# A change to a kernel

A Trainium2 kernel in Tile. Each change is traced through the code before it is run; then its result is given, and at the end why.

## The inputs

From the reference program:

~~~python
D_MODEL = 1024
BATCH = 1
SEQ = 512
DEPTH = 1
HEAD_DIM = 64
FOX_HEADS = 4
FOX_W = FOX_HEADS * HEAD_DIM
CONV_W = 256
CONV_K = 3
MLSTM_HEADS = 4
MLSTM_W = MLSTM_HEADS * HEAD_DIM
MLSTM_CHUNK = 64
SWA_Q_HEADS = 8
SWA_KV_HEADS = 2
SWA_W = SWA_Q_HEADS * HEAD_DIM
SWA_KV_W = SWA_KV_HEADS * HEAD_DIM
WINDOW = 128
Q_BLOCK = 128
REL_BUCKETS = 32
REL_MAX_DIST = 128
N_BRANCH = 4
D_FF = -(-8 * D_MODEL // (3 * 256)) * 256
EPS = 1e-6
SPLIT_SIZES = (FOX_W, FOX_W, FOX_W, FOX_HEADS,
               CONV_W, CONV_W, CONV_W,
               MLSTM_W, MLSTM_W, MLSTM_W, MLSTM_HEADS, MLSTM_HEADS, MLSTM_W,
               SWA_W, SWA_KV_W, SWA_KV_W,
               N_BRANCH * D_MODEL)
IN_COLS = sum(SPLIT_SIZES)
kernel_name = 'hybrid_fox_conv_mlstm_swa_block'
_drawn_inputs = setup_inputs
def setup_inputs(seed: int = 0) -> dict:
    key = jax.random.key(seed)
    ks = jax.random.split(key, 24)
    def nrm(k, shape, scale):
        return jax.random.normal(k, shape, jnp.float32) * scale
    return {
        'x': nrm(ks[0], (BATCH, SEQ, D_MODEL), 1.0),
        'rel_bias': nrm(ks[1], (REL_BUCKETS, SWA_Q_HEADS), 0.5),
        'attn_norm': 1.0 + nrm(ks[2], (DEPTH, D_MODEL), 0.05),
        'w_in': nrm(ks[3], (DEPTH, D_MODEL, IN_COLS), D_MODEL ** -0.5),
        'fox_f_bias': 3.0 + nrm(ks[4], (DEPTH, FOX_HEADS), 1.0),
        'fox_q_gain': 1.0 + nrm(ks[5], (DEPTH, HEAD_DIM), 0.05),
        'fox_k_gain': 1.0 + nrm(ks[6], (DEPTH, HEAD_DIM), 0.05),
        'conv_w': nrm(ks[7], (DEPTH, CONV_K, CONV_W), CONV_K ** -0.5),
        'mlstm_i_bias': nrm(ks[8], (DEPTH, MLSTM_HEADS), 0.1),
        'mlstm_f_bias': 4.0 + nrm(ks[9], (DEPTH, MLSTM_HEADS), 1.0),
        'mlstm_h_gain': 1.0 + nrm(ks[10], (DEPTH, MLSTM_W), 0.05),
        'swa_q_gain': 1.0 + nrm(ks[11], (DEPTH, HEAD_DIM), 0.05),
        'swa_k_gain': 1.0 + nrm(ks[12], (DEPTH, HEAD_DIM), 0.05),
        'swa_sinks': nrm(ks[13], (DEPTH, SWA_Q_HEADS), 1.0),
        'w_fox_out': nrm(ks[14], (DEPTH, FOX_W, D_MODEL), FOX_W ** -0.5),
        'w_conv_out': nrm(ks[15], (DEPTH, CONV_W, D_MODEL), CONV_W ** -0.5),
        'w_mlstm_out': nrm(ks[16], (DEPTH, MLSTM_W, D_MODEL), MLSTM_W ** -0.5),
        'w_swa_out': nrm(ks[17], (DEPTH, SWA_W, D_MODEL), SWA_W ** -0.5),
        'w_merge_out': nrm(ks[18], (DEPTH, D_MODEL, D_MODEL), D_MODEL ** -0.5),
        'ffn_norm': 1.0 + nrm(ks[19], (DEPTH, D_MODEL), 0.05),
        'w_gate': nrm(ks[20], (DEPTH, D_MODEL, D_FF), D_MODEL ** -0.5),
        'w_up': nrm(ks[21], (DEPTH, D_MODEL, D_FF), D_MODEL ** -0.5),
        'w_down': nrm(ks[22], (DEPTH, D_FF, D_MODEL), D_FF ** -0.5),
    }
def setup_inputs(seed=0):
    import zlib
    import numpy as np
    out = dict(_drawn_inputs(seed))
    spreads = {}
    factors = {'fox_q_gain': 7.141,
     'fox_k_gain': 7.031,
     'mlstm_i_bias': 64.0,
     'mlstm_h_gain': 4.112,
     'swa_q_gain': 8.0,
     'swa_k_gain': 8.0,
     'swa_sinks': 200.0,
     'rel_bias': 3.178}
    for name, (base, spread) in spreads.items():
        noise = np.random.default_rng([zlib.crc32(name.encode()), seed]).standard_normal(out[name].shape)
        drawn = base * np.exp(spread * noise) if base else spread * noise
        out[name] = __import__('jax').numpy.asarray(drawn.astype(out[name].dtype))
    for name, factor in factors.items():
        out[name] = (out[name] * factor).astype(out[name].dtype)
    return out
~~~

## The kernel

This version passes the check below. Parts that the changes do not touch are left out, as marked.

~~~python
from contextlib import ExitStack
import concourse.bass as bass
import concourse.tile as tile
from concourse import mybir
from concourse.masks import make_identity
from concourse._compat import with_exitstack
F32 = mybir.dt.float32
F32R = mybir.dt.float32r
BF16 = mybir.dt.bfloat16
AF = mybir.ActivationFunctionType
ALU = mybir.AluOpType
PSUM = bass.MemoryType.PSUM
DRAM = bass.MemoryType.DRAM
P = 128
D = 1024
NT = 512
NB = NT // P
KO = D // P
HD = 64
DFF = 2816
FB = DFF // P
EPS = 1e-6
NEG = -1.0e30
BIG = 3.0e38
LW = 384
FOX_H, ML_H, SWA_H, SWA_KV = 4, 4, 8, 2
NV = 396
C_AN, C_FN, C_FQ, C_FK, C_SQ, C_SK, C_HG, C_CW, C_GB = 0, 8, 16, 17, 18, 19, 20, 22, 28
N_COL = 29
TUNE = {
    "n_s": 58, "n_wk": 11, "w_raw": 4, "w_buf": 4, "w_ahead": 4, "mm": 4,
    "norm_lag": 18, "fox_p": 6, "fox_t": 4, "fox_v": 6, "swa_p": 10, "swa_t": 3, "swa_v": 5, "swa_d": 0,
    "ml_p": 4, "ml_v": 3, "ml_n": 8, "warm": 7, "xn_0": 3, "xn_p": 3,
}
@with_exitstack
def kernel_body(
    ctx: ExitStack,
    tc: tile.TileContext,
    xT: bass.AP,
    cols: bass.AP,
    sinks: bass.AP,
    rel_bias: bass.AP,
    onehot: bass.AP,
    w_tok: bass.AP,
    w_str: bass.AP,
    outT: bass.AP,
):
    nc = tc.nc
    const = ctx.enter_context(tc.tile_pool(name="const", bufs=1))
    big = ctx.enter_context(tc.tile_pool(name="big", bufs=1))
    psum = ctx.enter_context(tc.tile_pool(name="psum", bufs=1, space=PSUM))
    dram = ctx.enter_context(tc.tile_pool(name="dram", bufs=1, space=DRAM))
    N_S, N_WK = TUNE["n_s"], TUNE["n_wk"]
    W_RAW, W_BUF, W_AHEAD = TUNE["w_raw"], TUNE["w_buf"], TUNE["w_ahead"]
    def s_tile(name, dt=F32):
        return big.tile([P, NT], dt, tag="s", name=name, bufs=N_S)
    def wk(name, dt=F32):
        return big.tile([P, NT], dt, tag="wk", name=name, bufs=N_WK)
    def ps_mm(name):
        return psum.tile([P, NT], F32, tag="mm", name=name, bufs=TUNE["mm"])
    def ps_at(name):
        return psum.tile([P, NT], F32, tag="at", name=name, bufs=8 - TUNE["mm"])
    def small(name, n):
        return big.tile([P, n], F32, tag=f"sm{n}", name=name, bufs=4)
    nc.scalar.preload_act_table_set("natural_log_exp_and_others")
    col = const.tile([P, N_COL], F32, name="col")
    xc, wr = [], []
    for ko in range(KO):
        xc.append(wk(f"xc{ko}"))
        nc.sync.dma_start(xc[ko], xT[ko * P:(ko + 1) * P, :])
        if ko % 2 == 0:
            wr.append(big.tile([P, 2 * NV], F32, tag="wraw", name=f"wnr{ko}", bufs=W_RAW))
# ... lines 73 to 78 left out
    ident = const.tile([P, P], F32, name="ident")
    make_identity(nc, ident)
    ident_bf = const.tile([P, P], BF16, name="ident_bf")
    nc.gpsimd.tensor_copy(ident_bf, ident)
    ones = const.tile([P, 2], F32, name="ones")
    nc.gpsimd.memset(ones, 1.0)
    ones_r = const.tile([P, P], F32R, name="ones_r")
    nc.gpsimd.memset(ones_r.bitcast(F32), 1.0)
    blk = const.tile([P, P], F32R, name="blk")
# ... lines 88 to 90 left out
    mask_f = const.tile([P, P], F32, name="mask_f")
# ... lines 92 to 96 left out
    mask_bf = const.tile([P, P], BF16, name="mask_bf")
    nc.gpsimd.tensor_copy(mask_bf, mask_f)
    qgain = const.tile([P, 2], F32, name="qgain")
    nc.gpsimd.tensor_scalar(qgain[:, 0:1], col[:, C_FQ:C_FQ + 1], HD ** -0.5, None, op0=ALU.mult)
    nc.gpsimd.tensor_scalar(qgain[:, 1:2], col[:, C_SQ:C_SQ + 1], HD ** -0.5, None, op0=ALU.mult)
    def nc_table(name):
        tc.keep_in_program_order(nc.scalar.preload_act_table_set(name))
    def mm3(out, a, b, start, stop):
        nc.tensor.matmul(out, a[0], b[0], start=start, stop=False)
        nc.tensor.matmul(out, a[0], b[1], start=False, stop=False)
        nc.tensor.matmul(out, a[1], b[0], start=False, stop=stop)
    def split(hi, lo, src):
        nc.scalar.copy(hi, src)
        nc.vector.tensor_tensor(lo, src, hi.bitcast(F32), op=ALU.subtract)
    def scaled_split(hi, lo, src, scale):
        nc.scalar.activation(hi, src, AF.Copy, scale=scale)
        nc.vector.scalar_tensor_tensor(
            lo, src, scale, hi.bitcast(F32), op0=ALU.mult, op1=ALU.subtract)
    def rsqrt(v, out, y0, t):
        nc.scalar.activation(t, v, AF.Ln)
        nc.scalar.activation(y0, t, AF.Exp, scale=-0.5)
        nc.scalar.activation(t, y0, AF.Square)
        nc.vector.scalar_tensor_tensor(t, t, -0.5, v, op0=ALU.mult, op1=ALU.mult)
        nc.vector.scalar_tensor_tensor(out, t, 1.5, y0, op0=ALU.add, op1=ALU.mult)
    n_w = w_str.shape[0]
    stream = {"raw": 0, "split": 0, "raws": [], "ready": []}
    def w_load():
        i = stream["raw"]
        if i < n_w:
            stream["raw"] = i + 1
            raw = big.tile([P, 2 * NT], F32, tag="wraw", name=f"wr{i}", bufs=W_RAW)
            nc.sync.dma_start(raw, w_str[i])
            stream["raws"].append(raw)
    def w_split():
        i = stream["split"]
        if i >= n_w:
            return
        stream["split"] = i + 1
        while stream["raw"] <= min(i + W_RAW - 1, n_w - 1):
            w_load()
        hi = big.tile([P, 2 * NT], F32R, tag="whi", name=f"wh{i}", bufs=W_BUF)
        lo = big.tile([P, 2 * NT], F32R, tag="wlo", name=f"wl{i}", bufs=W_BUF)
        split(hi, lo, stream["raws"][i])
        for h in (slice(0, NT), slice(NT, 2 * NT)):
            stream["ready"].append((hi[:, h], lo[:, h]))
    def w_take():
        while len(stream["ready"]) <= W_AHEAD and stream["split"] < n_w:
            w_split()
        return stream["ready"].pop(0)
    def w_blk(w, j, n=P):
        return w[0][:, j * n:(j + 1) * n], w[1][:, j * n:(j + 1) * n]
    background, deferred = [], []
    pace = {"period": 4, "count": 0}
    def later(steps, fn):
        deferred.append([steps, fn])
    def bg():
        while background:
            try:
                next(background[0])
                return
            except StopIteration:
                background.pop(0)
    def tick():
        for d in deferred:
            d[0] -= 1
        due = [d for d in deferred if d[0] <= 0]
        for d in due:
            deferred.remove(d)
            d[1]()
        pace["count"] += 1
        if pace["count"] >= pace["period"] and not deferred:
            pace["count"] = 0
            bg()
    def flush(keep=0):
        while deferred:
            deferred.pop(0)[1]()
        while len(background) > keep:
            bg()
    warm = const.tile([P, NT], BF16, name="warm")
    nc.vector.memset(warm, 0.0)
    pw = ps_mm("warm_ps")
    for _ in range(TUNE["warm"]):
        nc.tensor.matmul(pw, warm[:, 0:P], warm, start=True, stop=True)
    xg = []
    ssq = wk("ssq")
    ps_n = [ps_at(f"psn{t}") for t in range(NB)]
    for ko in range(KO):
        g = col[:, C_AN + ko:C_AN + ko + 1]
        xh, xl = s_tile(f"xh{ko}", F32R), s_tile(f"xl{ko}", F32R)
        scaled_split(xh, xl, xc[ko], g)
        xg.append((xh, xl))
        half = slice((ko % 2) * NV, (ko % 2) * NV + NV)
        if ko % 2 == 0:
            wnh = big.tile([P, 2 * NV], F32R, tag="whi", name=f"wnh{ko}", bufs=W_BUF)
            wnl = big.tile([P, 2 * NV], F32R, tag="wlo", name=f"wnl{ko}", bufs=W_BUF)
            if ko:
                split(wnh, wnl, wr[ko // 2])
        if ko < 2:
            split(wnh[:, half], wnl[:, half], wr[0][:, half])
        wh, wl = wnh[:, half], wnl[:, half]
        for t in range(NB):
            tb = slice(t * P, (t + 1) * P)
            mm3(ps_n[t][:, 0:NV], (xh[:, tb], xl[:, tb]), (wh, wl), ko == 0, ko == KO - 1)
        if ko == 0:
            nc.scalar.activation(ssq, xc[ko], AF.Square)
        else:
            sq = wk(f"xsq{ko}")
            nc.scalar.activation(sq, xc[ko], AF.Square)
            nc.gpsimd.tensor_tensor(ssq, ssq, sq, op=ALU.add)
    rb_ = s_tile("r_b")
    epsv = s_tile("epsv")
    rcol = const.tile([P, NB], F32, name="rcol")
    def norm_rows(ssq, r_out, epsv_out, tag):
        pv = ps_mm(f"pv_{tag}")
        h, l = wk(f"sh_{tag}", F32R), wk(f"sl_{tag}", F32R)
        nc.vector.tensor_copy(h, ssq)
        nc.vector.tensor_tensor(l, ssq, h.bitcast(F32), op=ALU.subtract)
        nc.tensor.matmul(pv, ones_r, h, start=True, stop=False)
        nc.tensor.matmul(pv, ones_r, l, start=False, stop=True)
        v = wk(f"v_{tag}")
        nc.vector.tensor_scalar(v, pv, 1.0 / D, EPS, op0=ALU.mult, op1=ALU.add)
        if epsv_out is not None:
            nc.vector.tensor_scalar(epsv_out, v, EPS, None, op0=ALU.mult)
        rsqrt(v, r_out, wk(f"y0_{tag}"), wk(f"t_{tag}"))
    pc = ps_mm("pc")
    pcv = pc[:, 0:2 * NB].rearrange("p (t c) -> p t c", c=2)
    for t in range(NB):
        nc.tensor.matmul(pcv[:, t, :], ssq[:, t * P:(t + 1) * P], ones[:, 0:2], start=True, stop=True)
    vc, yc, tcl = small("vc", 4), small("yc", 4), small("tcl", 4)
    nc.vector.tensor_scalar(vc, pcv[:, :, 0], 1.0 / D, EPS, op0=ALU.mult, op1=ALU.add)
    rsqrt(vc, rcol, yc, tcl)
    norm_rows(ssq, rb_, epsv, "a")
    snk = const.tile([P, SWA_H], F32, name="snk")
    nc.sync.dma_start(snk, bass.AP(sinks.tensor, sinks.offset, [[0, P], [1, SWA_H]]))
    rb = const.tile([33, SWA_H], F32, name="rb")
    nc.gpsimd.memset(rb, NEG)
    nc.sync.dma_start(rb[0:32, :], rel_bias)
    oh = const.tile([33, LW], F32, name="oh")
    nc.sync.dma_start(oh, onehot)
    nsnk = const.tile([P, SWA_H], F32, name="nsnk")
    nc.gpsimd.tensor_scalar(nsnk, snk, -1.0, None, op0=ALU.mult)
    vf = [s_tile(f"vf{t}", F32R) for t in range(NB)]
    vs2 = [s_tile(f"vs{i}", F32R) for i in range(2)]
    vs = [vs2[t // 2][:, (t % 2) * 256:(t % 2) * 256 + 256] for t in range(NB)]
    gc = wk("gc")
    nc.gpsimd.memset(gc[:, 0:NB * 96], 0.0)
    gcv = gc[:, 0:NB * 96].rearrange("p (t g) -> p t g", g=96)
    for t in range(NB):
        r1 = rcol[:, t:t + 1]
        for v, c0, n in ((vf[t], 0, FOX_H), (vs[t], 256, SWA_KV)):
            vv = v.rearrange("p (h u d) -> p h u d", h=n, u=2)
            src = ps_n[t][:, c0:c0 + n * HD].rearrange("p (h d) -> p h d", h=n)
            scaled_split(vv[:, :, 0, :], vv[:, :, 1, :], src, r1)
        gdst = gcv[:, t, :].rearrange("p (a b) -> p a b", b=32)[:, :, 0:4]
        nc.vector.tensor_scalar(
            gdst, ps_n[t][:, 384:396].rearrange("p (a b) -> p a b", b=4), r1, None, op0=ALU.mult)
    d_rows = dram.tile([12, NT], F32, name="d_rows")
    acol = const.tile([P, NB, 4], F32, name="acol")
    negc, negm, gexp = [], [], []
    def bcast_row(name, row, part=P):
        t = s_tile(name)
        nc.scalar.dma_start(t, bass.AP(d_rows.tensor, d_rows.offset + row * NT, [[0, P], [1, NT]]))
        return t
    def gate_rows():
        yield
        pg = ps_at("pg")
# ... lines 263 to 273 left out
        on = wk("g_on")
# ... lines 275 to 284 left out
        nc.vector.tensor_copy(ai[32:36], u[64:68])
        nc.vector.tensor_tensor(ai[32:36], ai[32:36], c[32:36], op=ALU.subtract)
        m = wk("g_m")
        nc.vector.tensor_tensor_scan(m[32:36], on[32:36], ai[32:36], 0.0, op0=ALU.mult, op1=ALU.max)
        nc.vector.tensor_tensor(u[32:36], c[32:36], m[32:36], op=ALU.add)
        nc.scalar.activation(u[32:36], u[32:36], AF.Exp, scale=-1.0)
        nc.scalar.dma_start(d_rows[8:12], u[32:36])
        nc.vector.tensor_scalar(m[32:36], m[32:36], -1.0, None, op0=ALU.mult)
        nc.scalar.dma_start(d_rows[4:8], m[32:36])
        yield
        pa = ps_at("pa")
        for t in range(NB):
            nc.tensor.transpose(pa[:, t * 64:(t + 1) * 64], ai[0:64, t * P:(t + 1) * P], ident[0:64, 0:64])
        nc.vector.tensor_copy(acol, pa[:, 0:256].rearrange("p (t c) -> p t c", c=64)[:, :, 32:36])
        yield
    def ml_rows():
        for hh in range(ML_H):
            negm.append(bcast_row(f"negm{hh}", 4 + hh))
        for p in range(2):
            t = s_tile(f"gexp{p}")
            for j in range(2):
                nc.scalar.dma_start(
                    t[j * HD:(j + 1) * HD],
                    bass.AP(d_rows.tensor, d_rows.offset + (8 + 2 * p + j) * NT, [[0, HD], [1, NT]]))
            gexp.append(t)
    d_line = dram.tile([P, SWA_H, LW], F32, name="d_line")
    biasw = []
    def swa_bias_line():
        pl = ps_at("pl")
        nc.tensor.matmul(pl[0:SWA_H, 0:LW], rb, oh, start=True, stop=True)
        ln = wk("ln")
        nc.vector.tensor_copy(ln[0:SWA_H, 0:LW], pl[0:SWA_H, 0:LW])
        src = ln[0:SWA_H, 0:LW]
        src = bass.AP(src.tensor, src.offset, [src.ap[0], [0, P], [1, LW]])
        nc.scalar.dma_start(d_line.rearrange("p h w -> h p w"), src)
        yield
    def swa_bias_load():
        for i in range(4):
            t = s_tile(f"bw{i}")
            nc.scalar.dma_start(
                t.rearrange("p (h k) -> p h k", h=2),
                bass.AP(d_line.tensor, d_line.offset + 127 + 2 * i * LW,
                        [[SWA_H * LW - 1, P], [LW, 2], [1, 256]]))
            biasw.append(t)
    xn = []
    def normed_input(ko):
        t = wk(f"xs{ko}")
        nc.sync.dma_start(t, xT[ko * P:(ko + 1) * P, :])
        nc.gpsimd.tensor_tensor(t, t, rb_, op=ALU.mult)
        h, l = s_tile(f"xnh{ko}", F32R), s_tile(f"xnl{ko}", F32R)
        scaled_split(h, l, t, col[:, C_AN + ko:C_AN + ko + 1])
        xn.append((h, l))
    def proj(name, moving=None):
        ps = ps_mm(name)
        mv = moving or xn
        for ko in range(KO):
            if ko % 4 == 0:
                w = w_take()
            mm3(ps, w_blk(w, ko % 4), mv[ko], ko == 0, ko == KO - 1)
            tick()
        return ps
    def q_stack(name, src, scale=1.0):
        out = []
        for j in range(2):
            own, oth = slice(j * HD, j * HD + HD), slice(HD - j * HD, P - j * HD)
            t = s_tile(f"{name}q{j}", F32R)
            if scale == 1.0:
                split(t[own], t[oth], src[own])
            else:
                scaled_split(t[own], t[oth], src[own], scale)
            out.append(t)
        return out
    def k_stack(name, src):
        out = []
        for j in range(2):
            own, oth = slice(j * HD, j * HD + HD), slice(HD - j * HD, P - j * HD)
            a, b = s_tile(f"{name}a{j}", F32R), s_tile(f"{name}b{j}", F32R)
            nc.scalar.copy(a[own], src[own])
            nc.vector.tensor_copy(a[oth], a.bitcast(F32)[own])
            nc.vector.tensor_tensor(b[own], src[own], a.bitcast(F32)[own], op=ALU.subtract)
            nc.vector.tensor_copy(b[oth], b.bitcast(F32)[own])
            out.append((a, b))
        return out
    def head_normed(name, ps, gain, eps, then):
        qg, sq = s_tile(f"{name}g"), s_tile(f"{name}s")
        nc.scalar.activation(sq, ps, AF.Square)
        nc.scalar.activation(qg, ps, AF.Copy, scale=gain)
        s2 = sum_split(name, sq)
        later(TUNE["norm_lag"], lambda: head_normed_rest(name, qg, sq, s2, eps, then))
    def sum_split(name, sq):
        h, l = s_tile(f"{name}u", F32R), s_tile(f"{name}w", F32R)
        nc.vector.tensor_copy(h, sq)
        nc.gpsimd.tensor_tensor(l, sq, h.bitcast(F32), op=ALU.subtract)
        return h, l
    def head_sums(pm, s2):
        nc.tensor.matmul(pm, blk, s2[0], start=True, stop=False)
        nc.tensor.matmul(pm, blk, s2[1], start=False, stop=True)
    def head_normed_rest(name, qg, sq, s2, eps, then):
        pm = ps_at(f"{name}m")
        head_sums(pm, s2)
        v, y0 = wk(f"{name}v"), wk(f"{name}y")
        if eps is None:
            nc.vector.tensor_scalar(v, pm, 1.0 / HD, EPS, op0=ALU.mult, op1=ALU.add)
        else:
            nc.vector.scalar_tensor_tensor(v, pm, 1.0 / HD, eps, op0=ALU.mult, op1=ALU.add)
        rsqrt(v, sq, y0, sq)
        nc.gpsimd.tensor_tensor(qg, qg, sq, op=ALU.mult)
        then(qg)
    y = {}
    def pt_split(name, src, n):
        h, l = wk(f"{name}h", F32R), wk(f"{name}l", F32R)
        split(h[:, 0:n], l[:, 0:n], src)
        return h, l
    def staged(items, *stages):
        for i in range(len(items) + max(lag for lag, _ in stages)):
            for lag, fn in reversed(stages):
                if 0 <= i - lag < len(items):
                    fn(*items[i - lag])
            yield
# ... lines 404 to 422 left out
        def transposes(h, b):
            c0, n = b * P, NT - b * P
            pt = ps_at(f"ft{h}_{b}")
            for qt in range(b, NB):
                nc.tensor.transpose(
                    pt[:, (qt - b) * P:(qt - b + 1) * P], prob[h, qt][:, c0:c0 + P], ident)
            trans[h, b] = pt_split(f"fx{h}_{b}", pt[:, 0:n], n)
# ... lines 430 to 449 left out
    def swa_attention():
        ysw = []
        for g in range(SWA_KV):
            t = [big.tile([P, 2, NT], F32R, tag="ysw", name=f"ys{n}{g}", bufs=4) for n in "hl"]
# ... lines 454 to 456 left out
        def keys(b):
            return (0, 1) if b == 0 else ((b - 1) * P, 2)
# ... lines 459 to 495 left out
        def transposes(b, g):
            pp = prob.pop((b, g))
            for kk in range(keys(b)[1]):
                pt = ps_at(f"sx{b}_{g}_{kk}")
                for e in range(4):
                    c0 = (e % 2) * 256 + kk * P
                    nc.tensor.transpose(pt[:, e * P:(e + 1) * P], pp[e // 2][:, c0:c0 + P], ident)
                trans[b, g, kk] = pt_split(f"sy{b}_{g}_{kk}", pt, NT)
        def values(b, g):
            k0, nk = keys(b)
            po = ps_at(f"so{b}_{g}")
            for kk in range(nk):
                vv = vs[k0 // P + kk][:, g * P:(g + 1) * P]
                th = trans.pop((b, g, kk))
                nc.tensor.matmul(po, vv, th[0], start=kk == 0, stop=False)
                nc.tensor.matmul(po, vv, th[1], start=False, stop=kk == nk - 1)
            tmp, ys = wk(f"sv{b}_{g}"), wk(f"sw{b}_{g}")
            nc.scalar.copy(tmp[0:HD], po[HD:P])
            pov, tmv = (t.rearrange("p (i j t) -> p i j t", i=2, j=2) for t in (po, tmp))
            ysv = ys[:, 0:256].rearrange("p (i t) -> p i t", i=2)
            for j in range(2):
                nc.vector.tensor_tensor(ysv[j * HD:(j + 1) * HD], pov[0:HD, :, j, :], tmv[0:HD, :, j, :], op=ALU.add)
            yh, yl = ysw[g]
            tb = slice(b * P, (b + 1) * P)
            split(yh[:, :, tb], yl[:, :, tb], ysv)
        items = [(b, g) for b in range(NB) for g in range(SWA_KV)]
        yield from staged(items, (0, scores), (TUNE["swa_t"], transposes), (TUNE["swa_v"], values))
    def ml_attention(pair):
        weights, outs, hs = {}, {}, {}
        def scores(h, b):
            q2, (ka, kb) = mq[h // 2][h % 2], mk[h // 2][h % 2]
            c0, n = b * P, NT - b * P
            ps = ps_at(f"ms{h}_{b}")
            nc.tensor.matmul(ps[:, 0:n], ka[:, c0:c0 + P], q2[:, c0:NT], start=True, stop=False)
            nc.tensor.matmul(ps[:, 0:n], kb[:, c0:c0 + P], q2[:, c0:NT], start=False, stop=True)
            e = wk(f"me{h}_{b}")
            nc.vector.tensor_scalar(e[:, 0:n], negm[h][:, c0:NT], acol[:, b, h:h + 1], 0.0,
                                    op0=ALU.add, op1=ALU.min)
            nc.scalar.activation(e[:, 0:n], e[:, 0:n], AF.Exp)
            nc.gpsimd.affine_select(
                out=e[:, 0:P], in_=e[:, 0:P], pattern=[[1, P]], compare_op=ALU.is_ge,
                fill=0.0, base=0, channel_multiplier=-1)
            nc.vector.tensor_tensor(e[:, 0:n], ps[:, 0:n], e[:, 0:n], op=ALU.mult)
            weights[h, b] = pt_split(f"mx{h}_{b}", e[:, 0:n], n)
        def values(h, b):
            p = h // 2
            c0, n = b * P, NT - b * P
            if b == 0:
                outs[h] = ps_at(f"mo{h}")
            po, th, vv = outs[h], weights.pop((h, b)), vm[b]
            mm3(po[:, c0:NT], (vv[0][:, h * P:(h + 1) * P], vv[1][:, h * P:(h + 1) * P]),
                (th[0][:, 0:n], th[1][:, 0:n]), b == 0, b == NB - 1)
            if b < NB - 1 or h % 2 == 0:
                return
            pe, po = outs[h - 1], outs[h]
            dn, hh, sq = wk(f"mdn{p}"), wk(f"mh{p}"), wk(f"msq{p}")
            nc.scalar.activation(dn[0:HD], pe[HD:P], AF.Abs)
            nc.scalar.activation(dn[HD:P], po[0:HD], AF.Abs)
            nc.vector.tensor_tensor(dn, dn, gexp[p], op=ALU.max)
            for t in range(NB):
                nc.vector.reciprocal(dn[:, t * P:(t + 1) * P], dn[:, t * P:(t + 1) * P])
            nc.vector.tensor_tensor(hh[0:HD], pe[0:HD], dn[0:HD], op=ALU.mult)
            nc.vector.tensor_tensor(hh[HD:P], po[HD:P], dn[HD:P], op=ALU.mult)
            nc.scalar.activation(sq, hh, AF.Square)
            hs[p] = (dn, hh, sq, sum_split(f"ms{p}", sq))
        def normed(h, b):
            if b < NB - 1 or h % 2 == 0:
                return
            p = h // 2
            dn, hh, sq, s2 = hs[p]
            pm = ps_at(f"mpm{p}")
            head_sums(pm, s2)
            v = wk(f"mv{p}")
            nc.vector.tensor_scalar(v, pm, 1.0 / HD, EPS, op0=ALU.mult, op1=ALU.add)
            rsqrt(v, sq, dn, sq)
            nc.vector.scalar_tensor_tensor(hh, hh, col[:, C_HG + p:C_HG + p + 1], sq, op0=ALU.mult, op1=ALU.mult)
            nc.vector.scalar_tensor_tensor(hh, mo[p], 1.0, hh, op0=ALU.add, op1=ALU.mult)
            yh, yl = s_tile(f"ymh{p}", F32R), s_tile(f"yml{p}", F32R)
            scaled_split(yh, yl, hh, 0.5)
            y["mlstm"].append((yh, yl))
        items = [(2 * pair + j, b) for j in range(2) for b in range(NB)]
        yield from staged(items, (0, scores), (TUNE["ml_v"], values), (TUNE["ml_n"], normed))
    y["fox"], y["conv"], y["swa"], y["mlstm"] = [], [], [], []
    fq, fk, sq_, sk, mq, mk, mo, vm = [], [], [], [], [], [], [], []
# ... lines 580 to 586 left out
        ps = proj(f"pfk{p}", xg)
        head_normed(f"fk{p}", ps, col[:, C_FK:C_FK + 1], epsv, lambda k, p=p: fk.append(k_stack(f"fk{p}", k)))
        ps = proj(f"pfq{p}", xg)
        head_normed(f"fq{p}", ps, qgain[:, 0:1], epsv, lambda q, p=p: fq.append(q_stack(f"fq{p}", q)))
    for p in range(2):
        ps = proj(f"pcu{p}")
        u = wk(f"cu{p}")
        nc.scalar.copy(u, ps)
        ps = proj(f"pcc{p}")
        z = wk(f"cz{p}")
        nc.vector.tensor_tensor(z, ps, u, op=ALU.mult)
# ... lines 598 to 601 left out
        nc.scalar.activation(u, z, AF.Copy, scale=cw[2])
        nc.vector.scalar_tensor_tensor(u[:, 1:], z[:, :-1], cw[1], u[:, 1:], op0=ALU.mult, op1=ALU.add)
        nc.vector.scalar_tensor_tensor(u[:, 2:], z[:, :-2], cw[0], u[:, 2:], op0=ALU.mult, op1=ALU.add)
        ps = proj(f"pcb{p}")
        nc.vector.tensor_tensor(u, ps, u, op=ALU.mult)
        yh, yl = s_tile(f"ych{p}", F32R), s_tile(f"ycl{p}", F32R)
# ... lines 608 to 610 left out
    merged = []
    def gated(br, last, period=0, then=None):
        ys = y[br]
        nk = len(ys)
        per = 4 // nk
        w_out = None
        for d in range(KO):
            if d % per == 0:
                w_out = w_take()
            pg = proj(f"g{br}{d}")
            po = ps_mm(f"o{br}{d}")
            for k in range(nk):
                mm3(po, w_blk(w_out, (d % per) * nk + k), ys[k], k == 0, k == nk - 1)
                tick()
            t = wk(f"t{br}{d}")
            nc.scalar.activation(t, pg, AF.Tanh, scale=0.5)
            if acc[d] is None:
                acc[d] = s_tile(f"acc{d}")
                nc.vector.scalar_tensor_tensor(acc[d], t, 1.0, po, op0=ALU.add, op1=ALU.mult)
            else:
                nc.vector.scalar_tensor_tensor(t, t, 1.0, po, op0=ALU.add, op1=ALU.mult)
                nc.gpsimd.tensor_tensor(acc[d], acc[d], t, op=ALU.add)
            if last:
                mh, ml = s_tile(f"mgh{d}", F32R), s_tile(f"mgl{d}", F32R)
                scaled_split(mh, ml, acc[d], 0.5)
                merged.append((mh, ml))
            if d == TUNE["swa_d"] and then is not None:
                pace["period"] = period
                background.append(then())
    gated("conv", False)
    flush()
    swa_bias_load()
    nc_table("natural_log_exp_and_others")
    ps = proj("psk")
    head_normed("sk", ps, col[:, C_SK:C_SK + 1], None, lambda k: sk.extend(k_stack("sk", k)))
    for p in range(4):
        ps = proj(f"psq{p}")
        head_normed(f"sq{p}", ps, qgain[:, 1:2], None, lambda q, p=p: sq_.append(q_stack(f"sq{p}", q)))
    gated("fox", False, TUNE["swa_p"], swa_attention)
    wv = [w_take() for _ in range(4)]
    for t in range(NB):
        ps = ps_mm(f"pmv{t}")
        tb = slice(t * P, (t + 1) * P)
        for ko in range(KO):
            w = wv[ko // 2]
            mm3(ps[:, 0:256], (xn[ko][0][:, tb], xn[ko][1][:, tb]), w_blk(w, ko % 2, 256), ko == 0, ko == KO - 1)
            if ko % 2:
                tick()
        vh, vl = s_tile(f"vmh{t}", F32R), s_tile(f"vml{t}", F32R)
        vhv, vlv = (v.rearrange("p (g u d) -> p g u d", g=2, u=4) for v in (vh, vl))
        nc.gpsimd.memset(vhv[:, :, 1:3, :].bitcast(F32), 1.0)
        nc.gpsimd.memset(vlv[:, :, 1:3, :].bitcast(F32), 0.0)
        src = ps[:, 0:256].rearrange("p (g u d) -> p g u d", g=2, u=2)
        for j in range(2):
            split(vhv[:, :, 3 * j, :], vlv[:, :, 3 * j, :], src[:, :, j, :])
        vm.append((vh, vl))
    ml_rows()
    for p in range(2):
        ps = proj(f"pmk{p}")
        mk.append(k_stack(f"mk{p}", ps))
        ps = proj(f"pmq{p}")
        mq.append(q_stack(f"mq{p}", ps, HD ** -0.5))
        ps = proj(f"pmo{p}")
        t = s_tile(f"mo{p}")
        nc.scalar.activation(t, ps, AF.Tanh, scale=0.5)
        mo.append(t)
        if p == 0:
            flush()
            pace["period"] = TUNE["ml_p"]
        background.append(ml_attention(p))
    gated("swa", False)
    flush()
    gated("mlstm", True)
    x2, x2g = [], []
    ssq2 = wk("ssq2")
    for d in range(KO):
        xr = wk(f"xr{d}")
        nc.scalar.dma_start(xr, xT[d * P:(d + 1) * P, :])
        ps = proj(f"mg{d}", merged)
        t = s_tile(f"x2_{d}")
        nc.vector.tensor_tensor(t, ps, xr, op=ALU.add)
        x2.append(t)
        xh, xl = s_tile(f"x2h{d}", F32R), s_tile(f"x2l{d}", F32R)
        scaled_split(xh, xl, t, col[:, C_FN + d:C_FN + d + 1])
        x2g.append((xh, xl))
        if d == 0:
            nc.scalar.activation(ssq2, t, AF.Square)
        else:
            sq = wk(f"x2sq{d}")
            nc.scalar.activation(sq, t, AF.Square)
            nc.gpsimd.tensor_tensor(ssq2, ssq2, sq, op=ALU.add)
    r2 = s_tile("r2")
    act = []
    for f in range(FB):
        pg = proj(f"fg{f}", x2g)
        if f == 0:
            norm_rows(ssq2, r2, None, "f")
        pu = proj(f"fu{f}", x2g)
        gt, ut = wk(f"gt{f}"), wk(f"ut{f}")
        nc.vector.tensor_tensor(gt, pg, r2, op=ALU.mult)
        nc.scalar.activation(gt, gt, AF.Silu)
        nc.vector.tensor_tensor(ut, pu, r2, op=ALU.mult)
        nc.gpsimd.tensor_tensor(ut, ut, gt, op=ALU.mult)
        ah, al = s_tile(f"ah{f}", F32R), s_tile(f"al{f}", F32R)
        split(ah, al, ut)
        act.append((ah, al))
    w, j = None, 0
    for d in range(KO):
        ps = ps_mm(f"dn{d}")
        for f in range(FB):
            if j % 4 == 0:
                w = w_take()
            mm3(ps, w_blk(w, j % 4), act[f], f == 0, f == FB - 1)
            j += 1
        o = wk(f"o{d}")
        n = NT // 2 if d == KO - 1 else NT
        for c in range(0, NT, n):
            nc.vector.tensor_tensor(o[:, c:c + n], ps[:, c:c + n], x2[d][:, c:c + n], op=ALU.add)
            nc.sync.dma_start(outT[d * P:(d + 1) * P, c:c + n], o[:, c:c + n])
_INS = ["xT", "cols", "sinks", "rel_bias", "onehot", "w_tok", "w_str"]
_OUTS = [((D, NT), "float32")]
_TC = {"schedule_with_timeline_sim": True}
def _layout(inputs):
    import numpy as np
    i = {k: np.asarray(v) for k, v in inputs.items()}
    f32 = i["x"].dtype
    w_in = i["w_in"][0]
    sizes = [("fq", 256), ("fk", 256), ("fv", 256), ("ff", 4), ("cu", 256), ("cb", 256), ("cc", 256),
             ("mq", 256), ("mk", 256), ("mv", 256), ("mi", 4), ("mf", 4), ("mo", 256),
             ("sq", 512), ("sk", 128), ("sv", 128), ("g", 4096)]
    part, o = {}, 0
    for n, s in sizes:
        part[n] = w_in[:, o:o + s]
        o += s
    def blocks(w):
        k, m = w.shape
        return w.reshape(k // P, P, m // P, P).transpose(2, 1, 0, 3).reshape(m // P, P, k)
    def out_blocks(w):
        k, m = w.shape
        b = blocks(w)
        n = NT // k
        return b.reshape(m // P // n, n, P, k).transpose(0, 2, 1, 3).reshape(m // P // n, P, NT)
    w_tok = np.concatenate([part["fv"], part["sv"], part["ff"], part["mf"], part["mi"]], axis=1)
    w_tok = w_tok.reshape(KO // 2, 2, P, NV).transpose(0, 2, 1, 3).reshape(KO // 2, P, 2 * NV)
    B = {n: blocks(part[n]) for n in ("fq", "fk", "cu", "cb", "cc", "mq", "mk", "mo", "sq", "sk", "g")}
    seq = []
    def add(*tiles):
        for t in tiles:
            seq.extend(t.reshape(P, -1, NT).transpose(1, 0, 2))
# ... lines 760 to 763 left out
    def gates(br, w):
        ob = out_blocks(w)
        per = NT // w.shape[0]
        for d in range(KO):
            if d % per == 0:
                add(ob[d // per])
            add(B["g"][br * KO + d])
# ... lines 771 to 783 left out
    w_str = np.stack(seq).reshape(-1, 2, P, NT).transpose(0, 2, 1, 3).reshape(-1, P, 2 * NT)
# ... lines 785 to 787 left out
    for c, n in ((C_FQ, "fox_q_gain"), (C_FK, "fox_k_gain"), (C_SQ, "swa_q_gain"), (C_SK, "swa_k_gain")):
        cols[:, c] = np.tile(i[n][0], 2)
# ... lines 790 to 794 left out
    oh = np.zeros((33, LW), np.float32)
# ... lines 796 to 807 left out
def kernel(**inputs):
# ... lines 809 to 816 left out
    for name in _INS:
        a = _np.ascontiguousarray(laid[name])
        arrays[f"in_{name}_dram"] = a
        args.append(nc.dram_tensor(f"in_{name}_dram", a.shape, _mybir.dt.from_np(a.dtype), kind="ExternalInput").ap())
    for i, (shape, dtype) in enumerate(_OUTS):
        dt = _mybir.dt.from_np(_np.dtype(dtype))
        args.append(nc.dram_tensor(f"out_{i}_dram", shape, dt, kind="ExternalOutput").ap())
# ... lines 824 to 829 left out
~~~

## The check

Each version is built for the chip and then run in the instruction-level simulator with its race detector on. The run must end, and the outputs must be finite and agree with the reference within bounds. A version can fail by a data race, a semaphore race, a deadlock, NaN or inf, wrong values, a read of memory that it has not written, or a refusal by the build. The simulator fills memory that was never written with NaN and refuses most reads of bytes that still belong to an earlier tile. Tile gives a tile its slot at its first write; tiles of one tag take their slots in the order in which the code first writes them, while other ready work may be reordered; a deadlock over slots is found when the kernel is built.

## Change 1, to the kernel above

~~~diff
--- before.py
+++ after.py
@@ -25,10 +25,12 @@
 LW = 384
 FOX_H, ML_H, SWA_H, SWA_KV = 4, 4, 8, 2
 NV = 396
+MG0, FF0, DN0 = 65, 73, 117
+MG_ORDER = (0, 4, 1, 5, 2, 6, 3, 7)
 C_AN, C_FN, C_FQ, C_FK, C_SQ, C_SK, C_HG, C_CW, C_GB = 0, 8, 16, 17, 18, 19, 20, 22, 28
 N_COL = 29
 TUNE = {
-    "n_s": 58, "n_wk": 11, "w_raw": 4, "w_buf": 4, "w_ahead": 4, "mm": 4,
+    "n_s": 59, "n_wk": 11, "w_raw": 4, "w_buf": 4, "w_ahead": 4, "mm": 4,
     "norm_lag": 18, "fox_p": 6, "fox_t": 4, "fox_v": 6, "swa_p": 10, "swa_t": 3, "swa_v": 5, "swa_d": 0,
     "ml_p": 4, "ml_v": 3, "ml_n": 8, "warm": 7, "xn_0": 3, "xn_p": 3,
 }
@@ -118,14 +120,15 @@
         nc.scalar.activation(t, y0, AF.Square)
         nc.vector.scalar_tensor_tensor(t, t, -0.5, v, op0=ALU.mult, op1=ALU.mult)
         nc.vector.scalar_tensor_tensor(out, t, 1.5, y0, op0=ALU.add, op1=ALU.mult)
-    n_w = w_str.shape[0]
+    order = list(range(MG0)) + [MG0 + d for d in MG_ORDER]
+    n_w = len(order)
     stream = {"raw": 0, "split": 0, "raws": [], "ready": []}
     def w_load():
         i = stream["raw"]
         if i < n_w:
             stream["raw"] = i + 1
             raw = big.tile([P, 2 * NT], F32, tag="wraw", name=f"wr{i}", bufs=W_RAW)
-            nc.sync.dma_start(raw, w_str[i])
+            nc.sync.dma_start(raw, w_str[order[i]])
             stream["raws"].append(raw)
     def w_split():
         i = stream["split"]
@@ -172,7 +175,7 @@
             deferred.pop(0)[1]()
         while len(background) > keep:
             bg()
-    warm = const.tile([P, NT], BF16, name="warm")
+    warm = s_tile("warm", BF16)
     nc.vector.memset(warm, 0.0)
     pw = ps_mm("warm_ps")
     for _ in range(TUNE["warm"]):
@@ -207,7 +210,7 @@
     epsv = s_tile("epsv")
     rcol = const.tile([P, NB], F32, name="rcol")
     def norm_rows(ssq, r_out, epsv_out, tag):
-        pv = ps_mm(f"pv_{tag}")
+        pv = ps_at(f"pv_{tag}")
         h, l = wk(f"sh_{tag}", F32R), wk(f"sl_{tag}", F32R)
         nc.vector.tensor_copy(h, ssq)
         nc.vector.tensor_tensor(l, ssq, h.bitcast(F32), op=ALU.subtract)
@@ -231,7 +234,7 @@
     rb = const.tile([33, SWA_H], F32, name="rb")
     nc.gpsimd.memset(rb, NEG)
     nc.sync.dma_start(rb[0:32, :], rel_bias)
-    oh = const.tile([33, LW], F32, name="oh")
+    oh = s_tile("oh")[0:33, 0:LW]
     nc.sync.dma_start(oh, onehot)
     nsnk = const.tile([P, SWA_H], F32, name="nsnk")
     nc.gpsimd.tensor_scalar(nsnk, snk, -1.0, None, op0=ALU.mult)
@@ -307,24 +310,22 @@
                     t[j * HD:(j + 1) * HD],
                     bass.AP(d_rows.tensor, d_rows.offset + (8 + 2 * p + j) * NT, [[0, HD], [1, NT]]))
             gexp.append(t)
-    d_line = dram.tile([P, SWA_H, LW], F32, name="d_line")
+    d_line = dram.tile([SWA_H, LW], F32, name="d_line")
     biasw = []
     def swa_bias_line():
         pl = ps_at("pl")
         nc.tensor.matmul(pl[0:SWA_H, 0:LW], rb, oh, start=True, stop=True)
         ln = wk("ln")
         nc.vector.tensor_copy(ln[0:SWA_H, 0:LW], pl[0:SWA_H, 0:LW])
-        src = ln[0:SWA_H, 0:LW]
-        src = bass.AP(src.tensor, src.offset, [src.ap[0], [0, P], [1, LW]])
-        nc.scalar.dma_start(d_line.rearrange("p h w -> h p w"), src)
+        nc.scalar.dma_start(d_line, ln[0:SWA_H, 0:LW])
         yield
     def swa_bias_load():
         for i in range(4):
             t = s_tile(f"bw{i}")
             nc.scalar.dma_start(
                 t.rearrange("p (h k) -> p h k", h=2),
-                bass.AP(d_line.tensor, d_line.offset + 127 + 2 * i * LW,
-                        [[SWA_H * LW - 1, P], [LW, 2], [1, 256]]))
+                bass.AP(d_line.tensor, d_line.offset + 2 * i * LW,
+                        [[1, P], [LW, 2], [1, 256]]))
             biasw.append(t)
     xn = []
     def normed_input(ko):
@@ -343,12 +344,20 @@
             mm3(ps, w_blk(w, ko % 4), mv[ko], ko == 0, ko == KO - 1)
             tick()
         return ps
-    def q_stack(name, src, scale=1.0):
+    def rev(t):
+        n = t.shape[-1]
+        return bass.AP(t.tensor, t.offset + P - 1, [t.ap[0], [P, n // P], [-1, P]])
+    def q_stack(name, src, scale=1.0, falling=False):
         out = []
         for j in range(2):
             own, oth = slice(j * HD, j * HD + HD), slice(HD - j * HD, P - j * HD)
             t = s_tile(f"{name}q{j}", F32R)
-            if scale == 1.0:
+            if falling:
+                s3 = src[own].rearrange("p (b t) -> p b t", t=P)
+                hi, lo = rev(t[own]), rev(t[oth])
+                nc.scalar.copy(hi, s3)
+                nc.vector.tensor_tensor(lo, s3, rev(t.bitcast(F32)[own]), op=ALU.subtract)
+            elif scale == 1.0:
                 split(t[own], t[oth], src[own])
             else:
                 scaled_split(t[own], t[oth], src[own], scale)
@@ -516,8 +525,8 @@
             for j in range(2):
                 nc.vector.tensor_tensor(ysv[j * HD:(j + 1) * HD], pov[0:HD, :, j, :], tmv[0:HD, :, j, :], op=ALU.add)
             yh, yl = ysw[g]
-            tb = slice(b * P, (b + 1) * P)
-            split(yh[:, :, tb], yl[:, :, tb], ysv)
+            ysr = bass.AP(ysv.tensor, ysv.offset + P - 1, [ysv.ap[0], ysv.ap[1], [-1, P]])
+            split(yh[:, :, b * P:(b + 1) * P], yl[:, :, b * P:(b + 1) * P], ysr)
         items = [(b, g) for b in range(NB) for g in range(SWA_KV)]
         yield from staged(items, (0, scores), (TUNE["swa_t"], transposes), (TUNE["swa_v"], values))
     def ml_attention(pair):
@@ -645,7 +654,7 @@
     head_normed("sk", ps, col[:, C_SK:C_SK + 1], None, lambda k: sk.extend(k_stack("sk", k)))
     for p in range(4):
         ps = proj(f"psq{p}")
-        head_normed(f"sq{p}", ps, qgain[:, 1:2], None, lambda q, p=p: sq_.append(q_stack(f"sq{p}", q)))
+        head_normed(f"sq{p}", ps, qgain[:, 1:2], None, lambda q, p=p: sq_.append(q_stack(f"sq{p}", q, falling=True)))
     gated("fox", False, TUNE["swa_p"], swa_attention)
     wv = [w_take() for _ in range(4)]
     for t in range(NB):
@@ -681,52 +690,204 @@
     gated("swa", False)
     flush()
     gated("mlstm", True)
-    x2, x2g = [], []
+    ff_raw, ff_op = {}, {}
+    def ff_load(f):
+        if f >= FB:
+            return
+        r1 = big.tile([P, 2, NT], F32, tag="wraw", name=f"fr{f}", bufs=W_RAW)
+        r2_ = big.tile([P, 2, NT], F32, tag="wraw", name=f"fs{f}", bufs=W_RAW)
+        src = w_str[FF0 + 2 * f:FF0 + 2 * f + 2]
+        nc.sync.dma_start(r1, src[:, :, 0:NT].rearrange("i p c -> p i c"))
+        nc.sync.dma_start(r2_, src[:, :, NT:].rearrange("i p c -> p i c"))
+        ff_raw[f] = (r1, r2_)
+    def ff_sums(f):
+        if f >= FB:
+            return
+        r1, r2_ = ff_raw[f]
+        ta = big.tile([P, 2, NT], F32, tag="ysw", name=f"fta{f}", bufs=4)
+        t4 = big.tile([P, 2, NT], F32, tag="ysw", name=f"ftb{f}", bufs=4)
+        sub = lambda o, p, q: nc.gpsimd.tensor_tensor(o, p, q, op=ALU.subtract)
+        sub(ta[:, 0], r1[:, 1], r1[:, 0])
+        sub(ta[:, 1], r2_[:, 1], r1[:, 1])
+        sub(r1[:, 1], r2_[:, 1], ta[:, 0])
+        sub(t4[:, 0], r2_[:, 0], r1[:, 1])
+        ff_raw[f] = (r1, ta, r2_, t4[:, 0:1])
+    def ff_split(f, j):
+        if f >= FB:
+            return
+        src = ff_raw[f][j]
+        n = src.shape[1]
+        hi = big.tile([P, 2, NT], F32R, tag="whi", name=f"fh{f}_{j}", bufs=W_BUF)
+        lo = big.tile([P, 2, NT], F32R, tag="wlo", name=f"fl{f}_{j}", bufs=W_BUF)
+        split(hi[:, 0:n], lo[:, 0:n], src)
+        names = (("b11", "t2"), ("t1", "t3"), ("b21", "b22"), ("t4",))[j]
+        for i, nm in enumerate(names):
+            ff_op[f, nm] = (hi[:, i], lo[:, i])
+    HT = NT // 2
+    x2 = [None] * KO
+    xg_f = [None] * KO
+    left = {n: [None] * 4 for n in ("a11", "a12", "a22", "s1", "s2", "s3", "s4")}
+    a11 = [[s_tile(f"a11{n}{i}", F32R) for n in "hl"] for i in range(2)]
     ssq2 = wk("ssq2")
-    for d in range(KO):
+    def left_pair(k):
+        lo_, hi_ = xg_f[k], xg_f[k + 4]
+        ss = [s_tile(f"ls{k}{i}") for i in range(2)]
+        sv = [ss[i // 2][:, (i % 2) * HT:(i % 2) * HT + HT] for i in range(4)]
+        t1, t2 = slice(0, HT), slice(HT, NT)
+        nc.gpsimd.tensor_tensor(sv[0], lo_[:, t2], hi_[:, t2], op=ALU.add)
+        nc.gpsimd.tensor_tensor(sv[1], sv[0], lo_[:, t1], op=ALU.subtract)
+        nc.gpsimd.tensor_tensor(sv[2], lo_[:, t1], lo_[:, t2], op=ALU.subtract)
+        nc.gpsimd.tensor_tensor(sv[3], hi_[:, t1], sv[1], op=ALU.subtract)
+        c = slice((k % 2) * HT, (k % 2) * HT + HT)
+        h, l = a11[k // 2]
+        split(h[:, c], l[:, c], lo_[:, t1])
+        left["a11"][k] = (h[:, c], l[:, c])
+        h, l = s_tile(f"a2h{k}", F32R), s_tile(f"a2l{k}", F32R)
+        split(h, l, hi_)
+        left["a12"][k], left["a22"][k] = (h[:, t1], l[:, t1]), (h[:, t2], l[:, t2])
+        for i in range(2):
+            h, l = s_tile(f"lh{k}{i}", F32R), s_tile(f"ll{k}{i}", F32R)
+            split(h, l, ss[i])
+            left[f"s{2 * i + 1}"][k], left[f"s{2 * i + 2}"][k] = (h[:, t1], l[:, t1]), (h[:, t2], l[:, t2])
+    for n, d in enumerate(MG_ORDER):
         xr = wk(f"xr{d}")
         nc.scalar.dma_start(xr, xT[d * P:(d + 1) * P, :])
         ps = proj(f"mg{d}", merged)
         t = s_tile(f"x2_{d}")
         nc.vector.tensor_tensor(t, ps, xr, op=ALU.add)
-        x2.append(t)
-        xh, xl = s_tile(f"x2h{d}", F32R), s_tile(f"x2l{d}", F32R)
-        scaled_split(xh, xl, t, col[:, C_FN + d:C_FN + d + 1])
-        x2g.append((xh, xl))
-        if d == 0:
+        x2[d] = t
+        xg_f[d] = wk(f"xgf{d}")
+        nc.scalar.activation(xg_f[d], t, AF.Copy, scale=col[:, C_FN + d:C_FN + d + 1])
+        if n == 0:
             nc.scalar.activation(ssq2, t, AF.Square)
         else:
             sq = wk(f"x2sq{d}")
             nc.scalar.activation(sq, t, AF.Square)
             nc.gpsimd.tensor_tensor(ssq2, ssq2, sq, op=ALU.add)
+        if n % 2:
+            left_pair(d - 4)
+        if n == 4:
+            ff_load(0)
+        if n == 5:
+            ff_sums(0)
+        if n == 6:
+            ff_load(1)
+            ff_split(0, 0)
+            ff_split(0, 1)
+        if n == 7:
+            ff_split(0, 2)
+            ff_split(0, 3)
     r2 = s_tile("r2")
-    act = []
-    for f in range(FB):
-        pg = proj(f"fg{f}", x2g)
+    def product(ps, w, a, start, stop):
+        for k in range(4):
+            wb = slice(k * P, (k + 1) * P)
+            (wh, wl), (ah, al) = w, left[a][k]
+            nc.tensor.matmul(ps, wh[:, wb], ah, start=start and k == 0, stop=False, skip_group_check=True)
+            nc.tensor.matmul(ps, wh[:, wb], al, start=False, stop=False, skip_group_check=True)
+            nc.tensor.matmul(ps, wl[:, wb], ah, start=False, stop=stop and k == 3, skip_group_check=True)
+    HB = FB // 2
+    CUT = ((0, 6), (6, 5))
+    dn = {"load": 0, "split": 0, "raw": {}, "op": {}}
+    dn_list = [(p, d, c) for p in range(2) for d in range(KO) for c in range(2)]
+    def dn_load():
+        i = dn["load"]
+        dn["load"] = i + 1
+        p, d, c = dn_list[i]
+        at, n = (d * FB + p * HB + CUT[c][0]) * P, CUT[c][1] * P
+        raw = big.tile([P, 2 * NT], F32, tag="wraw", name=f"dr{i}", bufs=W_RAW)
+        done = 0
+        while done < n:
+            t, o = divmod(at + done, 2 * NT)
+            m = min(n - done, 2 * NT - o)
+            nc.sync.dma_start(raw[:, done:done + m], w_str[DN0 + t, :, o:o + m])
+            done += m
+        dn["raw"][i] = raw
+    def dn_split(to):
+        while dn["split"] < to:
+            i = dn["split"]
+            while dn["load"] < min(to + 1, len(dn_list)):
+                dn_load()
+            dn["split"] = i + 1
+            n = CUT[dn_list[i][2]][1] * P
+            hi = big.tile([P, 2 * NT], F32R, tag="whi", name=f"dh{i}", bufs=W_BUF)
+            lo = big.tile([P, 2 * NT], F32R, tag="wlo", name=f"dl{i}", bufs=W_BUF)
+            split(hi[:, 0:n], lo[:, 0:n], dn["raw"].pop(i)[:, 0:n])
+            dn["op"][i] = (hi, lo)
+    def unit(f, ahead):
+        op = lambda n: ff_op.pop((f, n))
+        bA, bB, bC = ps_mm(f"fa{f}")[:, 0:HT], ps_at(f"fb{f}")[:, 0:HT], ps_mm(f"fc{f}")[:, 0:HT]
+        gt, ut = wk(f"gt{f}"), wk(f"ut{f}")
+        t1, t2 = slice(0, HT), slice(HT, NT)
+        ahead[0]()
+        product(bA, op("b11"), "a11", True, True)
+        nc.scalar.copy(gt[:, t2], bA)
+        product(bB, op("t2"), "s2", True, True)
+        nc.vector.tensor_tensor(ut[:, t1], gt[:, t2], bB, op=ALU.add)
+        ahead[1]()
+        product(bC, op("t1"), "s1", True, True)
         if f == 0:
             norm_rows(ssq2, r2, None, "f")
-        pu = proj(f"fu{f}", x2g)
-        gt, ut = wk(f"gt{f}"), wk(f"ut{f}")
-        nc.vector.tensor_tensor(gt, pg, r2, op=ALU.mult)
+        product(bB, op("t3"), "s3", False, True)
+        nc.vector.tensor_tensor(ut[:, t2], gt[:, t2], bB, op=ALU.add)
+        nc.vector.tensor_tensor(ut[:, t2], ut[:, t2], bC, op=ALU.add)
+        ahead[2]()
+        product(bA, op("b21"), "a12", False, True)
+        product(bB, op("t4"), "a22", False, True)
+        nc.vector.tensor_tensor(gt[:, t2], gt[:, t2], bB, op=ALU.add)
+        nc.gpsimd.tensor_tensor(gt[:, t2], gt[:, t2], r2[:, t2], op=ALU.mult)
+        nc.vector.tensor_tensor(gt[:, t1], bA, r2[:, t1], op=ALU.mult)
         nc.scalar.activation(gt, gt, AF.Silu)
-        nc.vector.tensor_tensor(ut, pu, r2, op=ALU.mult)
+        product(bC, op("b22"), "s4", False, True)
+        nc.vector.tensor_tensor(ut[:, t1], ut[:, t1], bC, op=ALU.add)
+        ahead[3]()
         nc.gpsimd.tensor_tensor(ut, ut, gt, op=ALU.mult)
         ah, al = s_tile(f"ah{f}", F32R), s_tile(f"al{f}", F32R)
         split(ah, al, ut)
-        act.append((ah, al))
-    w, j = None, 0
-    for d in range(KO):
-        ps = ps_mm(f"dn{d}")
-        for f in range(FB):
-            if j % 4 == 0:
-                w = w_take()
-            mm3(ps, w_blk(w, j % 4), act[f], f == 0, f == FB - 1)
-            j += 1
-        o = wk(f"o{d}")
-        n = NT // 2 if d == KO - 1 else NT
-        for c in range(0, NT, n):
-            nc.vector.tensor_tensor(o[:, c:c + n], ps[:, c:c + n], x2[d][:, c:c + n], op=ALU.add)
-            nc.sync.dma_start(outT[d * P:(d + 1) * P, c:c + n], o[:, c:c + n])
+        return ah, al
+    def next_unit(f):
+        def loads():
+            if f + 1 != HB:
+                ff_load(f + 1)
+            ff_sums(f)
+        def rest():
+            ff_split(f, 2)
+            ff_split(f, 3)
+        return loads, lambda: ff_split(f, 0), lambda: ff_split(f, 1), rest
+    def next_down(p):
+        i = p * 2 * KO
+        return (lambda: dn_load()), (lambda: dn_split(i + 1)), (lambda: dn_split(i + 2)), (lambda: None)
+    for p in range(2):
+        act = []
+        for f in range(p * HB, p * HB + HB):
+            act.append(unit(f, next_unit(f + 1) if f + 1 < p * HB + HB else next_down(p)))
+        for d in range(KO):
+            ps = ps_mm(f"dn{p}_{d}")
+            for c in range(2):
+                i = (p * KO + d) * 2 + c
+                dn_split(min(i + 3, (p + 1) * 2 * KO))
+                if p == 0 and i == 10:
+                    ff_load(HB)
+                if p == 0 and i == 12:
+                    ff_sums(HB)
+                if p == 0 and i == 14:
+                    ff_split(HB, 0)
+                    ff_load(HB + 1)
+                w = dn["op"].pop(i)
+                for j in range(CUT[c][1]):
+                    f = CUT[c][0] + j
+                    mm3(ps, w_blk(w, j), act[f], f == 0, f == HB - 1)
+            if p == 0 and d == KO - 1:
+                for j in range(1, 4):
+                    ff_split(HB, j)
+            o = wk(f"o{p}_{d}")
+            n = NT // 2 if p and d == KO - 1 else NT
+            for c in range(0, NT, n):
+                nc.vector.tensor_tensor(o[:, c:c + n], ps[:, c:c + n], r2[:, c:c + n], op=ALU.mult)
+                if p == 0:
+                    nc.gpsimd.tensor_tensor(x2[d], x2[d], o, op=ALU.add)
+                else:
+                    nc.vector.tensor_tensor(o[:, c:c + n], o[:, c:c + n], x2[d][:, c:c + n], op=ALU.add)
+                    nc.sync.dma_start(outT[d * P:(d + 1) * P, c:c + n], o[:, c:c + n])
 _INS = ["xT", "cols", "sinks", "rel_bias", "onehot", "w_tok", "w_str"]
 _OUTS = [((D, NT), "float32")]
 _TC = {"schedule_with_timeline_sim": True}
~~~

### Trace

1. The diff in order.
 - Constants `MG0, FF0, DN0 = 65, 73, 117` and `MG_ORDER` are added; `n_s` goes from 58 to 59.
 - The weight stream is cut to 73 tiles through `order`.
 - `warm` and `oh` move from const to tag `s`.
 - `pv` in `norm_rows` moves from PSUM tag `mm` to tag `at`.
 - `d_line` shrinks to [8, 384], and the bias load gets partition step +1.
 - `rev` and `falling` reverse the SWA queries per 128 block; `ysr` reverses back.
 - The FFN becomes a seven-product scheme with new loads in `wraw`, `whi`, `wlo` and `ysw`. Its results are kept in 256-column views of PSUM tiles and accumulated with `start=False`. The down projection runs in two halves of 11.

2. Stream indices. Half tiles consumed before `mg`: fk/fq 8, conv projections 12, gated conv 4+16, sk/sq 10, gated fox 20, `wv` 4, mlstm projections 12, gated swa 8+16, gated mlstm 20. The sum is 130 halves, or 65 tiles. Eight `mg` tiles reach 73, and 44 gate/up tiles reach 117. The three constants agree.

3. Space. Tag `s` grows by 2048 bytes per partition, while `warm` (1024) and `oh` (1536) leave const. The net change is 512 bytes less.

4. Bias reversal. Before, partition p read line[127-p+k]; now it reads line[p+k], so partition p must hold query 127-p. `rev` has offset P-1 and step -1 within each block, so query t lands in column 127-t. `ysr` reads `ysv` with `[-1, P]` and undoes it. The highest line index is 127+255 = 382, inside 384. The body of `scores` is left out, so how it applies the bias is not seen.

5. FFN algebra. With r1 = (gate lo, up lo) and r2_ = (gate hi, up hi), the sums are T1 = B12-B11, T3 = B22-B12, T2 = B22-T1 and T4 = B21-T2. `sv` holds S1 = A21+A22, S2 = S1-A11, S3 = A11-A21 and S4 = A12-S2. In `unit`, bA ends as A11·B11 + A12·B21 = gate t1. `gt[:, t2]` becomes M1+M6+M7+M4 = gate t2. `ut[:, t1]` becomes M1+M6+M5+M3 = up t1, and `ut[:, t2]` becomes M1+M6+M7+M5 = up t2. `ut` lacks r2, but `o` is `ps * r2` per token, which restores it.

6. Does `start=False` after a read add correctly? The Trainium skill's PSUM page states that a matmul without the first flag adds where the bit is set, and that engine reads do not alter the bits. The first product of each bank had `start=True` on the same 256 columns, so the later products add.

7. Do the FFN weight slots cycle? In unit 0, `ff_split(1, 0)` needs the `whi` slot of `fh0_0`, whose two products, b11 and t2, stand before `ahead[1]`. `ff_split(1, 1)` follows t1 and t3; the last two splits follow b21, t4 and b22. In down trip i the split is of i+2, which needs the slot of i-2, already used. At i = 13, `dr16` is loaded early and held. At unit 11 `dr16`, `fr12`, `fs12` and `fr13` fill `wraw`, and `fs13` waits for `ff_split(12, 0)`, which does not need `fs13`. The wait resolves.

8. FFN slots of tag `s`: x2 8, a11 4, a2 8, lh/ll 16, r2 1, act 22. The sum is 59, exactly `n_s`. The second half's act tiles follow the first half's down products in the code.

9. Now `pv = ps_at(...)`. Tag `at` has `bufs=8 - TUNE["mm"]` = 4 slots. Before the first call, `ps_n = [ps_at(f"psn{t}") for t in range(NB)]` makes four tiles, and the ko loop writes all four. At `norm_rows(ssq, rb_, epsv, "a")` all four slots of `at` are occupied. The old tag `mm` held only `warm_ps` and `pc` there.

10. What releases a `psn` tile? Its last readers are in the later loop: `scaled_split(vv[:, :, 0, :], vv[:, :, 1, :], src, r1)` into `vf[t]` and `vs[t]`, and the `gdst` scale into `gc`. Both follow the `norm_rows` call in the code. Can they run ahead of it? Their data operand `r1` comes from `rcol`, which comes from `pc` in `mm`, not from `pv`. By data alone, they could run first and free a slot.

11. Slot order decides it. `vf` and `vs` are of tag `s`, as are `rb_` and `epsv`. The code first writes `epsv` with `tensor_scalar(epsv_out, v, EPS, ...)` and `rb_` with the last line of `rsqrt`, both inside `norm_rows`. The first writes of `oh` and `vf0` come after. Tiles of one tag are first written in code order, so `vf0` cannot be written before `epsv` and `rb_`, however many `s` slots are free. Tag `wk` gives the same obstacle to `gc`: `v_a`, `y0_a` and `t_a` precede it in first writes.

12. Closing the cycle. `epsv` and `rb_` need `v`; `v` reads `pv`. `pv`'s first write is `nc.tensor.matmul(pv, ones_r, h, start=True, ...)`, which needs a slot of `at`. A slot needs a `psn` tile released, which needs `vf`, `vs` and `gc` written. These must come after `epsv`, `rb_` and `v_a`. No edge of this ring depends on timing, and no other reader frees `psn` earlier. The second call, tag "f" in unit 0, meets only `fb0` in `at` and is harmless.

13. Could `warm` in tag `s` add another fault? It is first written before `xh0`, is last read by the warm-up matmuls and depends on nothing later. `oh` is read by the bias matmul only, and its write is already behind the ring.

14. Weighing. The algebra, indices, reversal and FFN slots close on the printed lines; unseen lines of `scores` remain open. The ring over tag `at` at the first `norm_rows` call is certain under first-write order. It stands early in the kernel and is met when the build schedules it, before any value is computed. The forecast is a deadlock over slots found at build.

Verdict before the run: it deadlocks (chance of passing: 8 in 100).

### Result

The version deadlocked.

~~~text
DeadlockException: Deadlock detected!
Tile pv_a_319 (needed by I-324, InstMatmult from kernel.py::217) is waiting for a slot of tag 'at' of pool 'psum' (bufs=4); all of that tag's slots are held by psn0_130, psn1_131, psn2_132, psn3_133.
Tile wh8_792 (needed by I-794, InstTensorCopy from kernel.py::111) is waiting for a slot of tag 'whi' of pool 'big' (bufs=4); all of that tag's slots are held by wh4_517, wh5_596, wh6_670, wh7_732.
Tile wr12_864 (needed by I-865, InstDMACopy from kernel.py::131) is waiting for a slot of tag 'wraw' of pool 'big' (bufs=4); all of that tag's slots are held by wr10_730, wr11_790, wr8_594, wr9_668.
If the tiles on a line above must be live at the same time, raise bufs= for their tag or give some of them another tag.
  line 985, in kernel: with _tile.TileContext(nc, **_TC) as tc:
~~~

## Trying a fix

Steps 9 to 12 found this ring: `pv_a_319` waits for tag `at`, whose 4 slots `psn0_130` to `psn3_133` hold. The repair must give only this first call another tag; `mm` has 4 slots and holds just `warm_ps` and `pc` there.

~~~diff
--- before.py
+++ after.py
@@ -211,5 +211,5 @@
     rcol = const.tile([P, NB], F32, name="rcol")
     def norm_rows(ssq, r_out, epsv_out, tag):
-        pv = ps_at(f"pv_{tag}")
+        pv = ps_mm(f"pv_{tag}") if tag == "a" else ps_at(f"pv_{tag}")
         h, l = wk(f"sh_{tag}", F32R), wk(f"sl_{tag}", F32R)
         nc.vector.tensor_copy(h, ssq)
~~~

The first `pv` becomes the third tile of `mm`, so `epsv` and `rb_` can be written before `vf0`, and the `psn` tiles are then released. The call in unit 0 keeps `at`, beside `fb0`. No space is added. The remaining risk is a fault that the deadlock hid: tag `s` is exactly full at 59, the weight slots are reused tightly, and the reversed bias meets unseen lines of `scores`. On the printed lines these close. Chance of passing: 84 in 100.

The patched version passed the check.

The run confirms that moving the first `pv` removes the deadlock and that no hidden fault fails the check; the patched version was not run on a chip. The patch cures the fault and gives up only that call's move to `at`. "must give only this first call another tag" is too strong: by the printed lines, calling `norm_rows` after the loop that copies the `psn` tiles would also break the ring; no run tested it.

## Why change 1 failed

The deciding rule is the check's own: a tile gets its slot at its first write, and tiles of one tag are first written in code order. It turns copies that are independent in data into ones that wait for `norm_rows`. Before the change `pv` took a free slot of `mm`, so the same order closed no ring. The message's lines on `whi` and `wraw` are likely consequences of the stopped weight stream.

On a chip. The build stops while the instructions are being ordered, so no program exists and nothing reaches a chip.

The trace in hindsight. The forecast was right. Steps 9 to 12 decided it, and they hold.

Recounted: 130 half tiles, 65 + 8 + 44 = 117, 59 tiles of tag `s`, and top index 382 all hold.

Step 10's question, whether the copies could run ahead, was closed by step 11's ordering rule; the message itself does not print that link. Step 4 rested on the left-out body of `scores`; the patched version, which keeps the reversal, settles that doubt, along with the FFN algebra and its slots, as far as the simulator goes.

To carry over. When a tile moves to another tag, in PSUM or SBUF, count the new tag's live tiles at each place where the moved tile is first written. If they fill the tag, check whether what releases them must wait for the moved tile, by data or because first-write order places a tile that their last readers write behind one that depends on it.
